# A change to a kernel

A Trainium2 kernel in raw Bass. Each change is traced through the code before it is run; then its result is given, and at the end why.

## The inputs

From the reference program:

~~~python
D_MODEL = 1024
BATCH = 1
SEQ = 512
DEPTH = 1
GRID_W = 64
ATT_HEADS = 8
ATT_KV_HEADS = 2
ATT_HEAD_DIM = 64
ATT_WIDTH = ATT_HEADS * ATT_HEAD_DIM
ATT_KV_WIDTH = ATT_KV_HEADS * ATT_HEAD_DIM
ROPE_AXIS_DIM = ATT_HEAD_DIM // 2
ROPE_THETA = 10000.0
Q_BLOCK = 128
HG_HEADS = 4
HG_F_DIM = 128
HG_I_DIM = 128
HG_F_WIDTH = HG_HEADS * HG_F_DIM
HG_WIDTH = HG_HEADS * HG_I_DIM
HG_CHUNK = 64
MIN_FORGET = 1e-6
N_BRANCHES = 2
N_EXPERTS = 16
EC_CAPACITY_FACTOR = 2
EXPERT_FF = 2048
NORM_EPS = 1e-6
IN_SPLITS = (ATT_WIDTH, ATT_KV_WIDTH, ATT_KV_WIDTH,
             HG_F_WIDTH, HG_F_WIDTH, HG_F_WIDTH,
             HG_WIDTH, HG_WIDTH,
             N_BRANCHES * D_MODEL)
IN_WIDTH = sum(IN_SPLITS)
D_MIX = D_MODEL
C_CONV = D_MIX // 2
C_POOL = D_MIX - C_CONV
CONV_HEADS = 8
CONV_WIDTH = 31
POOL_WINDOWS = (2, 4, 8, 16)
N_POOL_GROUPS = len(POOL_WINDOWS)
POOL_GROUP = C_POOL // N_POOL_GROUPS
D_IN = 2 * C_CONV + C_POOL
RMS_EPS = 1e-6
LN_EPS = 1e-5
def setup_inputs(seed=0):
    out = dict(first_inputs(seed))
    for name, value in second_inputs(seed + 1).items():
        if name != "x":
            out[name + "_2"] = value
    return out
def setup_inputs(seed=0):
    import zlib
    import numpy as np
    out = dict(_drawn_inputs(seed))
    spreads = {}
    factors = {'ada_b': 4.084,
     'norm_mix_w': 8.0,
     'norm_ffn_w': 7.7,
     'q_norm_w': 8.0,
     'k_norm_w': 8.0,
     'hg_norm_w': 8.0,
     'b_in_2': 57.424,
     'b_dw_2': 115.526,
     'ln_b_2': 200.0,
     'g_mix_2': 8.0,
     'ln_g_2': 64.0,
     's_pool_2': 8.0,
     'g_ffn_2': 8.0}
    for name, (base, spread) in spreads.items():
        noise = np.random.default_rng([zlib.crc32(name.encode()), seed]).standard_normal(out[name].shape)
        drawn = base * np.exp(spread * noise) if base else spread * noise
        out[name] = __import__('jax').numpy.asarray(drawn.astype(out[name].dtype))
    for name, factor in factors.items():
        out[name] = (out[name] * factor).astype(out[name].dtype)
    return out
~~~

## The kernel

This version passes the check below. Parts that the changes do not touch are left out, as marked.

~~~python
from contextlib import ExitStack
import numpy as np
import concourse.bass as bass
from concourse import mybir
F32 = mybir.dt.float32
ALU = mybir.AluOpType
ACT = mybir.ActivationFunctionType
AX = mybir.AxisListType.X
S, D, TC = 512, 1024, 4
KD = D // 128
NE, CAP, FF = 16, 64, 2048
EPS = 1e-6
LEVELS = (1, 2, 4, 8, 16, 32, 64)
WIN = (2, 4, 8, 16)
FT = 22
CST = {}
_o = 0
for _n, _w in (("ident", 128), ("ones", 128), ("tri", 128), ("bo64", 128), ("rot", 128), ("o128", 128),
               ("o512", 128), ("iota", 64), ("popc", 64), ("ropec", 512), ("ropes", 512), ("eps6", 1), ("eps5", 1),
               ("lev", 128 * 7)):
    CST[_n] = (_o, _w)
    _o += _w
NCST = _o
VEC = {}
_o = 0
for _n, _w in (("nmw", 8), ("nfw", 8), ("qn", 1), ("kn", 1), ("lb", 8), ("hgw", 1), ("bin", 12), ("wdw", 124),
               ("bdw", 4), ("lng", 4), ("lnb", 4), ("spool", 4), ("gmix", 8), ("gffn", 8), ("c", 8),
               ("wr", 128), ("wpool", 512)):
    VEC[_n] = (_o, _w)
    _o += _w
NVEC = _o
class Queue:
    def __init__(self, name):
        self.name, self.items, self.count, self.seen = name, [], 0, {}
    def wait(self, marks):
        for m in marks:
            if m is not None and self.seen.get(m[0], 0) < m[1]:
                self.seen[m[0]] = m[1]
                self.items.append(("wait", m))
    def do(self, fn, *marks):
        self.wait(marks)
        self.count += 1
        self.items.append(("inc", fn, (self.name, 1)))
        return (self.name, self.count)
    def quiet(self, fn, *marks):
        self.wait(marks)
        self.items.append(("run", fn))
    def dma(self, fn, sem, value, *marks):
        self.wait(marks)
        self.items.append(("inc", fn, (sem, 16)))
        return (sem, value)
    def emit(self, eng, sems):
        for it in self.items:
            if it[0] == "wait":
                eng.wait_ge(sems[it[1][0]], it[1][1])
            elif it[0] == "run":
                it[1](eng)
            else:
                it[1](eng).then_inc(sems[it[2][0]], it[2][1])
def build(nc, t, out):
    with ExitStack() as ctx:
        AR = 52800
        A = ctx.enter_context(nc.sbuf_tensor("arena", [128, AR], F32))
        PS = ctx.enter_context(nc.psum_tensor("ps", [128, 8, 512], F32))
        pe, dve, act, pool, sp = (Queue(n) for n in ("pe", "dve", "act", "pool", "sp"))
        dsems = {}
        def load(q, dst, src, sem, *marks):
            dsems[sem] = dsems.get(sem, 0) + 16
            return q.dma(lambda e: e.dma_start(dst, src), sem, dsems[sem], *marks)
        top = [0]
        def take(n):
            o = top[0]
            top[0] += n
            assert top[0] <= AR, top[0]
            return o
        def at(o, n):
            return A[:, o:o + n]
        def raw(o, dims):
            b = A[:, o:o + 1]
            return bass.AP(b.tensor, b.offset, [b.ap[0]] + [list(d) for d in dims])
        def bank(b, n=512, o=0):
            return PS[:, b, o:o + n]
        o_cst, o_vec = take(NCST), take(NVEC)
        def cst(n):
            return at(o_cst + CST[n][0], CST[n][1])
        def vec(n):
            return at(o_vec + VEC[n][0], VEC[n][1])
        def vcol(n, i):
            return at(o_vec + VEC[n][0] + i, 1)
        ident, ones, tri = cst("ident"), cst("ones"), cst("tri")
        sm = take(900)
        sm_top = [sm]
        def small(n):
            o = sm_top[0]
            sm_top[0] += n
            assert sm_top[0] <= sm + 900
            return o
        gate1_o, gate2_o = take(1024), take(1024)
        base = top[0]
        W = 2048
        NR0 = 6
        ring_o = [take(W) for _ in range(NR0)]
        work = top[0]
        chunks = []
        pos = [0]
        slots = list(range(NR0))
        last_user = {s: None for s in slots}
        slot_free = {s: () for s in slots}
        uses = {s: 0 for s in slots}
        class Chunk:
            pass
        def chunk(src, shape):
            c = Chunk()
            s = slots[pos[0] % len(slots)]
            pos[0] += 1
            parts = src if isinstance(src, list) else [src]
            uses[s] += len(parts)
            c.slot, c.prev, c.first = s, last_user[s], slot_free[s]
            last_user[s] = c
            c.released = None
            c.mark = (f"r{s}", 16 * uses[s])
            ap = at(ring_o[s], W)
            c.ap = ap.rearrange("p (k n) -> p k n", k=shape[0]) if shape[0] > 1 else ap
            n = shape[0] // len(parts)
            c.parts = [(c.ap if len(parts) == 1 else c.ap[:, n * i:n * i + n, :], v) for i, v in enumerate(parts)]
            chunks.append(c)
            return c
        def add_slot(o, marks):
            s = len(ring_o)
            ring_o.append(o)
            slots.append(s)
            last_user[s], uses[s], slot_free[s] = None, 0, tuple(marks)
        def col_chunk(w, n):
            return chunk(w[:, n * 256:(n + 1) * 256].rearrange("(k p) n -> p k n", p=128), (8, 256))
        m_cst = load(act, at(o_cst, NCST), t["cst"], "l_cst")
        m_vec = load(act, at(o_vec, NVEC), t["vec"], "l_vec")
        def reuse(lst):
            out = []
            for x in lst:
                out += list(x) if isinstance(x, list) else [x]
            return out
        bfree = {b: [] for b in range(8)}
        class Work:
            def __init__(self, start):
                self.o = start
            def take(self, n):
                o = self.o
                self.o += n
                assert self.o <= AR, self.o
                return o
        wk = Work(work)
        hT = wk.take(4096)
        QQ, KK = wk.take(2048), wk.take(2048)
        TTa, TTb = wk.take(2048), wk.take(1024)
        q0 = wk.take(1024)
        PT = wk.take(4096)
# ... lines 157 to 165 left out
        tmp = wk.take(2048)
        x_o, xs_o = QQ, PT
        assert PT + 4096 <= qT and QQ + 4096 <= PT
        acc_o, adab_o = tmp, PTa
        xv = t["x"].rearrange("b (c p) d -> p (b c) d", p=128)
        m_x = load(act, at(x_o, 4096).rearrange("p (c d) -> p c d", c=4), xv, "l_x")
        m_ab = load(act, A[0:1, adab_o:adab_o + 2048], t["ada_b"][:, 0:2048], "l_ab")
        csg, cact = small(8), small(8)
        a = act.do(lambda e: e.activation(at(csg, 8), vec("c"), ACT.Sigmoid), m_vec)
        m_c = dve.do(lambda e: e.tensor_tensor(at(cact, 8), at(csg, 8), vec("c"), ALU.mult), a, m_vec)
        lbe, lbr, lbs, lbv, oml = small(8), small(8), small(8), small(8), small(8)
        b = dve.do(lambda e: e.tensor_tensor(at(lbe, 8), vec("lb"), vec("lb"), ALU.subtract), m_vec)
        a = act.do(lambda e: e.activation(at(lbs, 8), at(lbe, 8), ACT.Exp), b)
        b = dve.do(lambda e: e.reciprocal(at(lbr, 8), at(lbs, 8)), a)
        b = dve.do(lambda e: e.tensor_tensor(at(lbs, 8), at(lbs, 8), at(lbr, 8), ALU.mult), b)
        b = dve.do(lambda e: e.tensor_tensor(at(lbv, 8), at(lbs, 8), at(lbs, 8), ALU.subtract), b)
        m_lb = dve.do(lambda e: e.tensor_scalar(at(oml, 8), at(lbv, 8), -1.0, 1.0, ALU.mult, ALU.add), b)
        def rms(x, xs, marks, free, scr, scr_marks):
            st = small(8)
            outm = []
            for c in range(TC):
                a = act.do(lambda e, c=c: e.activation(at(scr + 1024 * (c % 2), 1024), at(x + 1024 * c, 1024), ACT.Square,
                                                       scale=1.0 / 32, accum_out=at(st + c, 1)),
                           marks[c], *(scr_marks if c == 0 else ()))
                _, b = rsqrt(at(st + 4 + c, 1), at(st + c, 1), "eps6", a)
                outm.append(dve.do(lambda e, c=c: e.tensor_scalar(at(xs + 1024 * c, 1024), at(x + 1024 * c, 1024),
                                                                  at(st + 4 + c, 1), None, ALU.mult),
                                   b, *(free if c == 0 else ())))
            return outm
        def rsqrt(dst, src, eps, *marks):
            a = act.do(lambda e: e.activation(dst, src, ACT.Sqrt, bias=cst(eps)), *marks, m_cst)
            return a, dve.do(lambda e: e.reciprocal(dst, dst), a)
        def rsqrt_tile(dst, src, eps, *marks):
            a = act.do(lambda e: e.activation(dst, src, ACT.Ln, bias=cst(eps)), *marks, m_cst)
            return a, act.do(lambda e: e.activation(dst, dst, ACT.Exp, scale=-0.5), a)
        def turn(xs, marks, dst, scale, shift, sc_marks, free, banks):
            outm = []
            for k in range(KD):
                bk = banks[k % len(banks)]
                for c in range(TC):
                    f = lambda e, k=k, c=c, bk=bk: e.transpose(bank(bk, 128, 128 * c), at(xs + 1024 * c + 128 * k, 128), ident)
                    if c < TC - 1:
                        pe.quiet(f, m_cst, marks[c], *(bfree[bk] if c == 0 else ()))
                    else:
                        p = pe.do(f, m_cst, marks[c])
                fr = free if k == 0 else ()
                if k % 2 == 0:
                    m = dve.do(lambda e, k=k, bk=bk: e.tensor_scalar(
                        at(dst + 512 * k, 512), bank(bk), scale(k), shift(k) if shift else None, ALU.mult,
                        *((ALU.add,) if shift else ())), p, *sc_marks, *fr)
                elif shift:
                    m = act.do(lambda e, k=k, bk=bk: e.activation(at(dst + 512 * k, 512), bank(bk), ACT.Identity,
                                                                  bias=shift(k), scale=scale(k)), p, *sc_marks, *free)
                else:
                    m = act.do(lambda e, k=k, bk=bk: e.activation(at(dst + 512 * k, 512), bank(bk), ACT.Copy,
                                                                  scale=scale(k)), p, *sc_marks, *free)
                bfree[bk] = [m]
                outm.append(m)
            return outm
        ada_free = [None]
        ada_m = [None]
        def ada_steps(j, acc_o, *marks):
            for k in range(KD):
                c = chunk(t["ada_w"][k * 128:(k + 1) * 128, j * 2048:(j + 1) * 2048], (1, 2048))
                if k == 0:
                    m = dve.do(lambda e, c=c: e.tensor_scalar(at(acc_o, 2048), c.ap, at(cact, 1), None, ALU.mult),
                               c.mark, m_c, ada_free[0], *marks)
                else:
                    m = dve.do(lambda e, c=c, k=k: e.scalar_tensor_tensor(
                        out=at(acc_o, 2048), in0=c.ap, scalar=at(cact + k, 1), in1=at(acc_o, 2048),
                        op0=ALU.mult, op1=ALU.add), c.mark, m)
                c.released = ada_m[0] = m
                yield
        def ada_cols(acc_o, half, m, m_bias, bk, o):
            for i in range(8):
                n = half * 1024 + 128 * i
                pe.quiet(lambda e, n=n, i=i: e.matmul(bank(bk, 1, o + i), at(acc_o + n, 128), ones[:, 0:1], start=True, stop=False),
                         m, m_cst, *(bfree[bk] if i == 0 else ()))
                p = pe.do(lambda e, n=n, i=i: e.matmul(bank(bk, 1, o + i), A[0:1, adab_o + n:adab_o + n + 128],
                                                       A[0:1, o_cst + CST["ones"][0]:o_cst + CST["ones"][0] + 1],
                                                       start=False, stop=True), m_bias)
            return p
        def ada_row(acc_o, half, m, m_bias, dst):
            for i in range(2):
                n = half * 1024 + 512 * i
                bk = 2 + i
                pe.quiet(lambda e, n=n, bk=bk: e.matmul(bank(bk), ones, at(acc_o + n, 512), start=True, stop=False),
                         m, m_cst, *bfree[bk])
                p = pe.do(lambda e, n=n, bk=bk: e.matmul(bank(bk), A[0:1, o_cst + CST["ones"][0]:o_cst + CST["ones"][0] + 128],
                                                         A[0:1, adab_o + n:adab_o + n + 512], start=False, stop=True), m_bias)
                r = act.do(lambda e, i=i, bk=bk: e.activation(at(dst + 512 * i, 512), bank(bk), ACT.Copy), p)
                bfree[bk] = [r]
            return p, r
        def scale_shift(bk, o_sh, o_sc, p, wname):
            sh, sc = small(8), small(8)
            m1 = dve.do(lambda e: e.tensor_copy(at(sh, 8), bank(bk, 8, o_sh)), p)
            m2 = dve.do(lambda e: e.scalar_tensor_tensor(out=at(sc, 8), in0=bank(bk, 8, o_sc), scalar=1.0, in1=vec(wname),
                                                         op0=ALU.add, op1=ALU.mult), p, m_vec)
            bfree[bk] = [m2]
            return sh, sc, m2
        scr1 = ohg - 0
        m_xs = rms(x_o, xs_o, [m_x] * 4, (), oatt, ())
        for _ in ada_steps(0, acc_o):
            pass
        m_acc = ada_m[0]
        p = ada_cols(acc_o, 0, m_acc, m_ab, 7, 0)
        p = ada_cols(acc_o, 1, m_acc, m_ab, 7, 8)
        sh1, sc1, m_ss1 = scale_shift(7, 0, 8, p, "nmw")
        ada_free[0] = p
        m_hT = turn(xs_o, m_xs, hT, lambda k: at(sc1 + k, 1), lambda k: at(sh1 + k, 1), [m_ss1], (), [0, 1, 2, 3])
        hTk = lambda k: at(hT + 512 * k, 512)
        p_turn = (pe.name, pe.count)
        dbank = [0]
        def next_bank(banks):
            dbank[0] += 1
            return banks[dbank[0] % len(banks)]
        def dense_T(bk, c, j, rhs, marks, nk=8, off=0, release=True):
            for k in range(nk):
                f = lambda e, k=k: e.matmul(bank(bk), c.ap[:, off + k, 128 * j:128 * j + 128], rhs(k),
                                            start=(k == 0), stop=(k == nk - 1))
                mk = [c.mark, marks[k]] + (bfree[bk] if k == 0 else [])
                if k < nk - 1:
                    pe.quiet(f, *mk)
                else:
                    p = pe.do(f, *mk)
            if release:
                c.released = p
            return p
        def dense_tok(bk, c, tc, n, lhs, marks, o=0):
            for k in range(8):
                f = lambda e, k=k: e.matmul(bank(bk, n, o), lhs(k, tc), c.ap[:, k, 0:n], start=(k == 0), stop=(k == 7))
                mk = [c.mark, marks[k]] + (bfree[bk] if k == 0 else [])
                if k < 7:
                    pe.quiet(f, *mk)
                else:
                    p = pe.do(f, *mk)
            c.released = p
            return p
        hT_lhs = lambda k, tc: at(hT + 512 * k + 128 * tc, 128)
        w_in = t["w_in"]
        DB = [0, 1]
        tmp_free = {i: None for i in range(4)}
        ti = [0]
        def tmp_get():
            i = ti[0] % 4
            ti[0] += 1
            return i, tmp + 512 * i
        hg_free = {"QQ": [p_turn], "KK": [p_turn], "TTa": [p_turn], "TTb": [p_turn], "q0": [p_turn], "PT": [p_turn],
                   "V": [p_turn], "sgh": [p_turn]}
        st = {}
# ... lines 316 to 371 left out
        def level_mask(li):
            return raw(o_cst + CST["lev"][0] + 128 * li, [(0, 4), (1, 128)]).bitcast(mybir.dt.uint32)
# ... lines 374 to 474 left out
        def raw_ps(bk, o, dims):
            b = PS[:, bk, o:o + 1]
            return bass.AP(b.tensor, b.offset, [b.ap[0]] + [list(d) for d in dims])
        ohg_m = [None] * 4
        hgt = wk.take(1024)
        KC = wk.take(1024)
# ... lines 481 to 525 left out
        AB = [4, 5]
# ... lines 527 to 534 left out
                    def put(o, o2, r, g, q=q):
                        q_marks[q] = dve.do(lambda e: e.tensor_tensor(at(qT + 512 * q, 512), at(o, 512), at(o2, 512), ALU.add), r, g, p_turn)
                        return q_marks[q]
# ... lines 538 to 542 left out
            def put(o, o2, r, g):
                b = dve.do(lambda e: e.tensor_tensor(at(o2, 512), at(o, 512), at(o2, 512), ALU.add), r, g, p_turn)
                for kv in range(2):
                    for half in range(2):
                        m = act.do(lambda e, kv=kv, half=half: e.activation(
                            A[64 * half:64 * half + 64, kd + 512 * kv:kd + 512 * kv + 512],
                            A[64 * kv:64 * kv + 64, o2:o2 + 512], ACT.Copy), b)
                    kd_marks[kv] = m
                return m
# ... lines 552 to 568 left out
        def attention():
# ... lines 570 to 590 left out
            for n, (h, ic) in enumerate(steps):
# ... lines 592 to 595 left out
                P = Pb + 512 * (n % 2)
# ... lines 597 to 622 left out
        def weave(*gens, until=None):
            gens = [g if isinstance(g, tuple) else (g, 1) for g in gens]
            while gens:
                for g in list(gens):
                    for _ in range(g[1]):
                        try:
                            next(g[0])
                        except StopIteration:
                            gens.remove(g)
                            if g[0] is until:
                                return
                            break
        def seq(*gens):
            for g in gens:
                yield from g
# ... lines 638 to 643 left out
        MBK = [0, 1, 2, 3, 4, 5, 6, 7]
# ... lines 645 to 650 left out
        sh2, sc2 = small(8), small(8)
# ... lines 652 to 692 left out
        X = hT
        X = AR - 4096
        m_x2 = None
        res_t = PT
        def residual_out(w, lhs, marks, X, xm, gate, gate_m, tmps, t_free, banks):
            res = list(xm)
            for n in range(4):
                c = col_chunk(w, n)
                for h in range(2):
                    bk = next_bank(banks)
                    for tc in (2 * h, 2 * h + 1):
                        p = dense_tok(bk, c, tc, 256, lhs, marks, 256 * (tc % 2))
                    xa = raw(X + 2048 * h + 256 * n, [(1024, 2), (1, 256)])
                    pv = bank(bk).rearrange("p (a n) -> p a n", a=2)
                    if gate is None:
                        m = dve.do(lambda e, xa=xa, pv=pv: e.tensor_tensor(xa, xa, pv, ALU.add), p, *xm)
                        bfree[bk] = [m]
                    else:
                        i = (2 * n + h) % 2
                        ta = at(tmps + 512 * i, 512).rearrange("p (a n) -> p a n", a=2)
                        b = dve.do(lambda e, ta=ta, pv=pv, n=n: e.tensor_tensor(
                            ta, pv, raw(gate + 256 * n, [(0, 2), (1, 256)]), ALU.mult), p, gate_m, t_free[i])
                        bfree[bk] = [b]
                        m = dve.do(lambda e, xa=xa, ta=ta: e.tensor_tensor(xa, xa, ta, ALU.add), b, *xm)
                        t_free[i] = m
                    res[2 * h] = res[2 * h + 1] = m
            return res
        X = qT
        assert X + 4096 <= oatt
        m_x2 = load(act, at(X, 4096).rearrange("p (c d) -> p c d", c=4), xv, "l_x", *oatt_m, (pe.name, pe.count))
        mg_lhs = lambda k, tc: at(mg + 512 * k + 128 * tc, 128)
        m_X = residual_out(t["w_out"], mg_lhs, mg_m, X, [m_x2] * 4, gate1_o, m_g1, PT, [mg_m[7], mg_m[7]], [0, 1, 2, 3, 4, 5])
        p_wout = (pe.name, pe.count)
        w1 = Work(hT)
        xs2 = w1.take(4096)
        h2T = w1.take(4096)
        assert w1.o <= X
        m_xs2 = rms(X, xs2, m_X, [p_wout], oatt, [p_wout])
        m_h2 = turn(xs2, m_xs2, h2T, lambda k: at(sc2 + k, 1), lambda k: at(sh2 + k, 1), [m_sc2, m_sh2], [p_wout], [0, 1, 2, 3])
        lg, aff, rst = small(64), small(64), small(16)
        for tc in range(TC):
            for k in range(KD):
                f = lambda e, tc=tc, k=k: e.matmul(bank(4, 16, 16 * tc), at(h2T + 512 * k + 128 * tc, 128),
                                                   at(o_vec + VEC["wr"][0] + 16 * k, 16), start=(k == 0), stop=(k == 7))
                if k < 7:
                    pe.quiet(f, m_h2[k], *bfree[4])
                else:
                    p = pe.do(f, m_h2[k])
        p_lg = p
        r3 = lambda o: at(o, 64).rearrange("p (c e) -> p c e", c=4)
        r16 = lambda o: raw(o, [(1, 4), (0, 16)])
        b = dve.do(lambda e: e.tensor_reduce(at(rst, 4), bank(4, 64).rearrange("p (c e) -> p c e", c=4), AX, ALU.max), p)
        b = dve.do(lambda e: e.tensor_tensor(r3(lg), bank(4, 64).rearrange("p (c e) -> p c e", c=4), r16(rst), ALU.subtract), b)
        bfree[4] = [b]
        a = act.do(lambda e: e.activation(at(lg, 64), at(lg, 64), ACT.Exp), b)
        b = dve.do(lambda e: e.tensor_reduce(at(rst + 4, 4), r3(lg), AX, ALU.add), a)
        b = dve.do(lambda e: e.reciprocal(at(rst + 8, 4), at(rst + 4, 4)), b)
        m_aff = dve.do(lambda e: e.tensor_tensor(r3(aff), r3(lg), r16(rst + 8), ALU.mult), b)
        w2 = Work(X + 4096)
        affT, wkT, m8, mskT = w2.take(512), w2.take(512), small(8), small(64)
        for tc in range(TC):
            f = lambda e, tc=tc: e.transpose(PS[0:16, 5, 128 * tc:128 * tc + 128], at(aff + 16 * tc, 16), ident)
            if tc < 3:
                pe.quiet(f, m_aff, *bfree[5], *m_xs2)
            else:
                p = pe.do(f)
        m = dve.do(lambda e: e.tensor_copy(A[0:16, affT:affT + 512], PS[0:16, 5, :]), p, *m_xs2)
        bfree[5] = [m]
        for r in range(CAP // 8):
            src = affT if r % 2 == 0 else wkT
            dst = wkT if r % 2 == 0 else affT
            m = dve.do(lambda e, src=src: e.max(A[0:16, m8:m8 + 8], A[0:16, src:src + 512]), m)
            m = dve.do(lambda e, src=src, dst=dst: e.match_replace(A[0:16, dst:dst + 512], A[0:16, m8:m8 + 8],
                                                                   A[0:16, src:src + 512], -1.0), m)
# ... lines 767 to 775 left out
        bfree[5] = [m_msk]
# ... lines 777 to 787 left out
        bfree[4] = [b]
# ... lines 789 to 793 left out
        w2 = Work(X + 4096)
        xeT = [w2.take(512), w2.take(512)]
        hidT = [w2.take(1024), w2.take(1024)]
        YE = w2.take(1024)
        OH = [w2.take(256), w2.take(256)]
        OHW = w2.take(512)
        OHWT = w2.take(512)
# ... lines 801 to 851 left out
        def combine(ym):
            for tc in range(TC):
                for dh in range(2):
                    bk = 6 + dh
                    p = pe.do(lambda e, tc=tc, dh=dh, bk=bk: e.matmul(
                        bank(bk), at(OHWT + 128 * tc, 128), at(YE + 512 * dh, 512), start=True, stop=True),
                        one_hot["T"], *ym, *bfree[bk])
                    xa = at(X + 1024 * tc + 512 * dh, 512)
                    m = dve.do(lambda e, xa=xa, bk=bk: e.tensor_tensor(xa, xa, bank(bk), ALU.add), p, *m_xs2)
                    bfree[bk] = [m]
                    m_X[tc] = m
            return p
        gather(0)
        ym = pending = None
        for ex in range(NE):
# ... lines 867 to 922 left out
            if z == 0:
                ym = []
            for dh in range(2):
                ym.append(dve.do(lambda e, dh=dh, z=z: e.tensor_tensor(
                    A[64 * z:64 * z + 64, YE + 512 * dh:YE + 512 * dh + 512], PS[64 * dh:64 * dh + 64, 4, :],
                    A[64 * dh:64 * dh + 64, gate2_o + 512 * dh:gate2_o + 512 * dh + 512], ALU.mult),
                    p, ye_free, m_g2, *route_end))
            bfree[4] = ym[-1:]
# ... lines 931 to 934 left out
        ex_end = [p_ex, m_X[3], ym[-1], (dve.name, dve.count), (act.name, act.count)]
        del slots[NR0:]
        extra = [last_user[s] for s in range(NR0, len(ring_o))]
        extra_m = [c.released for c in extra if c is not None]
        end = ex_end + extra_m
        xnT = xs2
        w1 = Work(xnT + 4096)
        U = w1.take(4 * 542)
        cv = w1.take(2048)
        yT_conv = w1.take(2048)
        tp = w1.take(2048)
        assert w1.o <= X
        w2 = Work(X + 4096)
        psb = w2.take(2048 + 64)
        yT_pool = w2.take(2048)
        gf_o = gate1_o
        m_gf = load(act, at(gf_o, 1024), bass.AP(t["g_final_2"].tensor, t["g_final_2"].offset, [[0, 128], [1, 1024]]), "l_gf", *end)
        xsn = xnT + 4096 - 4096
        xs3 = U
        assert xs3 + 4096 <= tp
        m_xs = rms(X, xs3, m_X, end, tp, end)
        m_xn = turn(xs3, m_xs, xnT, lambda k: vcol("gmix", k), None, [m_vec], end, [0, 1, 2, 3])
        p_t = (pe.name, pe.count)
        xn = lambda k: at(xnT + 512 * k, 512)
        pads = dve.do(lambda e: e.memset(raw(U, [(542, 4), (1, 30)]), 0.0), p_t)
        padp = dve.do(lambda e: e.memset(raw(psb, [(528, 4), (1, 16)]), 0.0), *end)
        u_m = [None] * 4
        tfree = [p_t, p_t, p_t, p_t]
        tn_ = [0]
        def tget():
            i = tn_[0] % 4
            tn_[0] += 1
            return i, tp + 512 * i
        def second_in():
            for n in range(2):
                cg = col_chunk(t["w_in_2"], 2 + n)
                ca = col_chunk(t["w_in_2"], n)
                for j in range(2):
                    ti_ = 2 * n + j
                    bg = next_bank([0, 1, 2, 3])
                    p = dense_T(bg, cg, j, xn, m_xn)
                    i, o = tget()
                    a = act.do(lambda e, bg=bg, o=o, ti_=ti_: e.activation(at(o, 512), bank(bg), ACT.Sigmoid, bias=vcol("bin", 4 + ti_)),
                               p, tfree[i])
                    bfree[bg] = [a]
                    ba = next_bank([0, 1, 2, 3])
                    p = dense_T(ba, ca, j, xn, m_xn)
                    u_m[ti_] = dve.do(lambda e, ba=ba, o=o, ti_=ti_: e.scalar_tensor_tensor(
                        out=at(U + 542 * ti_ + 30, 512), in0=bank(ba), scalar=vcol("bin", ti_), in1=at(o, 512),
                        op0=ALU.add, op1=ALU.mult), p, a, p_t)
                    bfree[ba] = [u_m[ti_]]
                    tfree[i] = u_m[ti_]
                    yield
            for n in range(2):
                c = col_chunk(t["w_in_2"], 4 + n)
                for j in range(2):
                    g = 2 * n + j
# ... lines 992 to 1036 left out
        def conv():
# ... lines 1038 to 1041 left out
            for i in range(3):
# ... lines 1043 to 1045 left out
                NP = 12 if i == 0 else 0
# ... lines 1047 to 1064 left out
            for k in range(31):
                p = pe.do(lambda e, k=k: e.matmul(bank(6), at(DG + 128 * k, 128), at(U + 542 * 3 + k, 512),
                                                  start=(k == 0), stop=(k == 30)), u_m[3], pads, dg[k], *bfree[6])
            cv_m[3] = act.do(lambda e: e.activation(at(cv + 1536, 512), bank(6), ACT.Identity, bias=vcol("bdw", 3)), p, p_t)
            bfree[6] = [cv_m[3]]
            yield
# ... lines 1071 to 1074 left out
        DG = w1.take(31 * 128)
        assert w1.o <= X
        weave(second_in(), conv())
        for i in range(4):
# ... lines 1079 to 1081 left out
        for i in range(4):
            d_m.append(dve.do(lambda e, i=i: e.tensor_tensor(at(cv + 512 * i, 512), at(cv + 512 * i, 512), bank(4), ALU.subtract), p))
            s_m.append(act.do(lambda e, i=i: e.activation(at(tp + 512 * i, 512), at(cv + 512 * i, 512), ACT.Square), d_m[i], *tfree, *pt_free))
        bfree[4] = [d_m[-1]]
        for i in range(4):
            p = pe.do(lambda e, i=i: e.matmul(bank(5), cst("o512"), at(tp + 512 * i, 512), start=(i == 0), stop=(i == 3)), s_m[i], *bfree[5])
        rs = U
        a2, m = rsqrt_tile(at(rs, 512), bank(5), "eps5", p, *cv_m)
        bfree[5] = [a2]
        for i in range(4):
            b = dve.do(lambda e, i=i: e.tensor_tensor(at(cv + 512 * i, 512), at(cv + 512 * i, 512), at(rs, 512), ALU.mult), m, s_m[i])
            y_m[i] = act.do(lambda e, i=i: e.activation(at(yT_conv + 512 * i, 512), at(cv + 512 * i, 512), ACT.Silu,
                                                        bias=vcol("lnb", i), scale=vcol("lng", i)), b, p_t)
        y_lhs = lambda k, tc: at((yT_conv + 512 * k if k < 4 else yT_pool + 512 * (k - 4)) + 128 * tc, 128)
        m_X = residual_out(t["w_out_2"], y_lhs, y_m, X, m_X, None, None, None, None, [0, 1, 2, 3, 6, 7])
        p_o2 = (pe.name, pe.count)
        end2 = [p_o2, (act.name, act.count), (dve.name, dve.count)]
        xs4 = X + 4096
        hid_o = xnT + 4096
        scr = xs4 + 4096
        m_xs = rms(X, xs4, m_X, end2, scr, end2)
        m_xn = turn(xs4, m_xs, xnT, lambda k: vcol("gffn", k), None, [m_vec], end2, [0, 1, 2, 3])
        p_t = (pe.name, pe.count)
        assert hid_o + FT * 512 + 2048 <= X
        tq = hid_o + FT * 512
        tqf = [None] * 4
        hm = [None] * FT
        for n in range(FT // 2):
            cg = col_chunk(t["w_gate_2"], n)
            cu = col_chunk(t["w_up_2"], n)
            for j in range(2):
                f_ = 2 * n + j
                o = tq + 512 * (f_ % 4)
                bg = next_bank([0, 1, 2, 3])
                p = dense_T(bg, cg, j, xn, m_xn)
                a = act.do(lambda e, bg=bg, o=o: e.activation(at(o, 512), bank(bg), ACT.Silu), p, tqf[f_ % 4], *end2)
                bfree[bg] = [a]
                bu = next_bank([0, 1, 2, 3])
                p = dense_T(bu, cu, j, xn, m_xn)
                hm[f_] = dve.do(lambda e, bu=bu, o=o, f_=f_: e.tensor_tensor(at(hid_o + 512 * f_, 512), at(o, 512), bank(bu), ALU.mult),
                                p, a, p_t)
                bfree[bu] = [hm[f_]]
                tqf[f_ % 4] = hm[f_]
        for n in range(FT // 2):
            c = chunk(t["w_down_2"][n * 256:(n + 1) * 256, :].rearrange("(k p) n -> p k n", p=128), (2, 1024))
            for k in range(2):
                f_ = 2 * n + k
                for tc in range(TC):
                    for dh in range(2):
                        f = lambda e, c=c, k=k, f_=f_, tc=tc, dh=dh: e.matmul(
                            bank(2 * tc + dh), at(hid_o + 512 * f_ + 128 * tc, 128), c.ap[:, k, 512 * dh:512 * dh + 512],
                            start=(f_ == 0), stop=(f_ == FT - 1))
                        if (k, tc, dh) == (1, 3, 1) or f_ == FT - 1:
                            p = pe.do(f, c.mark, hm[f_], *(bfree[2 * tc + dh] if f_ == 0 else ()))
                            if f_ == FT - 1:
                                st["dn", tc, dh] = p
                        else:
                            pe.quiet(f, c.mark, hm[f_], *(bfree[2 * tc + dh] if f_ == 0 else ()))
            c.released = p
        fin = small(8)
        so = xnT
        ov = out.rearrange("b (c p) d -> p (b c) d", p=128)
        p_last = p
        for tc in range(TC):
            for dh in range(2):
                xa = at(X + 1024 * tc + 512 * dh, 512)
                m = dve.do(lambda e, xa=xa, tc=tc, dh=dh: e.tensor_tensor(xa, xa, bank(2 * tc + dh), ALU.add), st["dn", tc, dh], m_X[tc])
            a = act.do(lambda e, tc=tc: e.activation(at(so + 1024 * tc, 1024), at(X + 1024 * tc, 1024), ACT.Square, scale=1.0 / 32,
                                                     accum_out=at(fin + tc, 1)), m, hm[FT - 1])
            _, b = rsqrt(at(fin + 4 + tc, 1), at(fin + tc, 1), "eps6", a)
            b = dve.do(lambda e, tc=tc: e.scalar_tensor_tensor(out=at(so + 1024 * tc, 1024), in0=at(X + 1024 * tc, 1024),
                                                               scalar=at(fin + 4 + tc, 1), in1=at(gf_o, 1024),
                                                               op0=ALU.mult, op1=ALU.mult), b, m_gf)
            load(act, ov[:, tc, :], at(so + 1024 * tc, 1024), "l_out", b)
        act.wait([("l_out", 64)])
        for c in chunks:
            marks = list(c.first) + ([c.prev.released] if c.prev is not None else [])
            for dst, src in c.parts:
                sp.dma(lambda e, dst=dst, src=src: e.dma_start(dst, src), c.mark[0], c.mark[1], *marks)
        sems = {n: ctx.enter_context(nc.semaphore(n)) for n in
                ["pe", "dve", "act", "pool"] + list(dsems) + [f"r{s}" for s in range(len(ring_o))]}
        block = ctx.enter_context(nc.Block())
        @block.sync
        def _(e):
            sp.emit(e, sems)
        @block.scalar
        def _(e):
            act.emit(e, sems)
        @block.vector
        def _(e):
            dve.emit(e, sems)
        @block.gpsimd
        def _(e):
            pool.emit(e, sems)
        @block.tensor
        def _(e):
            pe.emit(e, sems)
# ... lines 1179 to 1181 left out
    def put(n, v):
        c[:, CST[n][0]:CST[n][0] + CST[n][1]] = v
# ... lines 1184 to 1202 left out
    where = np.stack([(tok // 64).astype(f), (tok % 64).astype(f)])
# ... lines 1204 to 1212 left out
_BIG = ["ada_w", "w_in", "w_branch_att", "w_branch_hg", "w_out", "w_exp_gate", "w_exp_up", "w_exp_down",
        "w_in_2", "w_out_2", "w_gate_2", "w_up_2", "w_down_2"]
def kernel(**inputs):
# ... lines 1216 to 1219 left out
    for n in _BIG:
        arrays[n] = g[n].reshape(g[n].shape[1:])
    def cols(a, k):
        return np.ascontiguousarray(a).reshape(k, 128).T
    parts = {
# ... lines 1225 to 1237 left out
    for n, a in arrays.items():
        feed[f"in_{n}"] = a
        t[n] = nc.dram_tensor(f"in_{n}", a.shape, mybir.dt.from_np(a.dtype), kind="ExternalInput").ap()
    out = nc.dram_tensor("out_0", (1, S, D), F32, kind="ExternalOutput").ap()
# ... lines 1242 to 1245 left out
~~~

## The check

Each version is built for the chip and then run in the instruction-level simulator with its race detector on. The run must end, and the outputs must be finite and agree with the reference within bounds. A version can fail by a data race, a semaphore race, a deadlock, NaN or inf, wrong values, a read of memory that it has not written, or a refusal by the build. The simulator fills memory that was never written with NaN and refuses most reads of bytes that still belong to an earlier tile.

## Change 1, to the kernel above

~~~diff
--- before.py
+++ after.py
@@ -3,10 +3,12 @@
 import concourse.bass as bass
 from concourse import mybir
 F32 = mybir.dt.float32
+F32R = mybir.dt.float32r
 ALU = mybir.AluOpType
 ACT = mybir.ActivationFunctionType
 AX = mybir.AxisListType.X
 S, D, TC = 512, 1024, 4
+BASE = 16512
 KD = D // 128
 NE, CAP, FF = 16, 64, 2048
 EPS = 1e-6
@@ -59,8 +61,8 @@
                 it[1](eng).then_inc(sems[it[2][0]], it[2][1])
 def build(nc, t, out):
     with ExitStack() as ctx:
-        AR = 52800
-        A = ctx.enter_context(nc.sbuf_tensor("arena", [128, AR], F32))
+        AR = 52992
+        A = nc.alloc_sbuf_tensor_at("arena", [128, AR], F32, offset=BASE)
         PS = ctx.enter_context(nc.psum_tensor("ps", [128, 8, 512], F32))
         pe, dve, act, pool, sp = (Queue(n) for n in ("pe", "dve", "act", "pool", "sp"))
         dsems = {}
@@ -75,6 +77,8 @@
             return o
         def at(o, n):
             return A[:, o:o + n]
+        def part(name, o, n, dtype=F32R):
+            return nc.alloc_sbuf_tensor_at(name, [128, n], dtype, offset=BASE + 4 * o)
         def raw(o, dims):
             b = A[:, o:o + 1]
             return bass.AP(b.tensor, b.offset, [b.ap[0]] + [list(d) for d in dims])
@@ -95,6 +99,7 @@
             sm_top[0] += n
             assert sm_top[0] <= sm + 900
             return o
+        take(-top[0] % 8)
         gate1_o, gate2_o = take(1024), take(1024)
         base = top[0]
         W = 2048
@@ -140,6 +145,9 @@
                 out += list(x) if isinstance(x, list) else [x]
             return out
         bfree = {b: [] for b in range(8)}
+        def split(src, hi, lo, *marks, free=()):
+            a = act.do(lambda e: e.activation(hi, src, ACT.Copy), *marks, *free)
+            return dve.do(lambda e: e.tensor_tensor(lo, src, hi.bitcast(F32), ALU.subtract), a, *marks, *free)
         class Work:
             def __init__(self, start):
                 self.o = start
@@ -1096,50 +1104,103 @@
         m_X = residual_out(t["w_out_2"], y_lhs, y_m, X, m_X, None, None, None, None, [0, 1, 2, 3, 6, 7])
         p_o2 = (pe.name, pe.count)
         end2 = [p_o2, (act.name, act.count), (dve.name, dve.count)]
-        xs4 = X + 4096
-        hid_o = xnT + 4096
-        scr = xs4 + 4096
+        hid_o = work
+        tq = hid_o + FT * 512
+        XH = part("xh", tq + 2048, 4096)
+        assert tq + 2048 + 4096 <= X
+        w2 = Work(X + 4096)
+        wo = w2.take(8192)
+        WH = [part(f"wh{i}", wo + 4096 * i, 2048) for i in range(2)]
+        WL = [part(f"wl{i}", wo + 4096 * i + 2048, 2048) for i in range(2)]
+        XL = part("xl", w2.take(4096), 4096)
+        ring = part("ring", ring_o[0], NR0 * W, F32)
+        hidf = part("hidf", hid_o, FT * 512, F32)
+        xs4, scr, xnT = wo, wo + 4096, hid_o
         m_xs = rms(X, xs4, m_X, end2, scr, end2)
         m_xn = turn(xs4, m_xs, xnT, lambda k: vcol("gffn", k), None, [m_vec], end2, [0, 1, 2, 3])
         p_t = (pe.name, pe.count)
-        assert hid_o + FT * 512 + 2048 <= X
-        tq = hid_o + FT * 512
+        m_x3 = [split(hidf[:, 512 * k:512 * k + 512], XH[:, 512 * k:512 * k + 512], XL[:, 512 * k:512 * k + 512], m_xn[k], free=end2)
+                for k in range(KD)]
+        w_free = [[p_t, *m_xs], [p_t, *m_xs]]
+        wn = [0]
+        def split_chunk(c):
+            i = wn[0] % 2
+            wn[0] += 1
+            m = c.released = split(ring[:, W * c.slot:W * c.slot + W], WH[i][:, :], WL[i][:, :], c.mark, free=w_free[i])
+            return i, m
+        def dense_3(bk, i, m, j):
+            for k in range(KD):
+                o, x = 256 * k + 128 * j, slice(512 * k, 512 * k + 512)
+                pe.quiet(lambda e, o=o, x=x, k=k: e.matmul(bank(bk), WH[i][:, o:o + 128], XH[:, x], start=(k == 0), stop=False),
+                         m, m_x3[k], *(bfree[bk] if k == 0 else ()))
+                pe.quiet(lambda e, o=o, x=x: e.matmul(bank(bk), WH[i][:, o:o + 128], XL[:, x], start=False, stop=False))
+                f = lambda e, o=o, x=x, k=k: e.matmul(bank(bk), WL[i][:, o:o + 128], XH[:, x], start=False, stop=(k == KD - 1))
+                if k < KD - 1:
+                    pe.quiet(f)
+                else:
+                    p = pe.do(f)
+            w_free[i] = [p]
+            return p
+        def down_chunk(n):
+            return chunk(t["w_down_2"][n * 256:(n + 1) * 256, :].rearrange("(k p) n -> p k n", p=128), (2, 1024))
         tqf = [None] * 4
         hm = [None] * FT
+        gate_w, up_w = [split_chunk(col_chunk(t[n], 0)) for n in ("w_gate_2", "w_up_2")]
         for n in range(FT // 2):
-            cg = col_chunk(t["w_gate_2"], n)
-            cu = col_chunk(t["w_up_2"], n)
+            sg_m = [None] * 2
             for j in range(2):
                 f_ = 2 * n + j
                 o = tq + 512 * (f_ % 4)
-                bg = next_bank([0, 1, 2, 3])
-                p = dense_T(bg, cg, j, xn, m_xn)
-                a = act.do(lambda e, bg=bg, o=o: e.activation(at(o, 512), bank(bg), ACT.Silu), p, tqf[f_ % 4], *end2)
-                bfree[bg] = [a]
-                bu = next_bank([0, 1, 2, 3])
-                p = dense_T(bu, cu, j, xn, m_xn)
-                hm[f_] = dve.do(lambda e, bu=bu, o=o, f_=f_: e.tensor_tensor(at(hid_o + 512 * f_, 512), at(o, 512), bank(bu), ALU.mult),
-                                p, a, p_t)
-                bfree[bu] = [hm[f_]]
+                bk = next_bank([0, 1, 2, 3])
+                p = dense_3(bk, *gate_w, j)
+                sg_m[j] = act.do(lambda e, bk=bk, o=o: e.activation(at(o, 512), bank(bk), ACT.Silu), p, tqf[f_ % 4], *end2)
+                bfree[bk] = [sg_m[j]]
+            gate_w = split_chunk(col_chunk(t["w_gate_2"], n + 1) if n + 1 < FT // 2 else down_chunk(0))
+            for j in range(2):
+                f_ = 2 * n + j
+                o = tq + 512 * (f_ % 4)
+                bk = next_bank([0, 1, 2, 3])
+                p = dense_3(bk, *up_w, j)
+                hm[f_] = dve.do(lambda e, bk=bk, o=o, f_=f_: e.tensor_tensor(at(hid_o + 512 * f_, 512), at(o, 512), bank(bk), ALU.mult),
+                                p, sg_m[j], p_t, m_x3[-1])
+                bfree[bk] = [hm[f_]]
                 tqf[f_ % 4] = hm[f_]
+            up_w = split_chunk(col_chunk(t["w_up_2"], n + 1) if n + 1 < FT // 2 else down_chunk(1))
+        h_free = [p, p]
+        down_w = [gate_w, up_w]
+        def hid_parts(n):
+            o = 2048 * (n % 2)
+            return XH[:, o:o + 1024], XH[:, o + 1024:o + 2048]
+        mh_next = split(hidf[:, 0:1024], *hid_parts(0), hm[1], free=[p])
         for n in range(FT // 2):
-            c = chunk(t["w_down_2"][n * 256:(n + 1) * 256, :].rearrange("(k p) n -> p k n", p=128), (2, 1024))
+            i, m = down_w[n % 2]
+            z = n % 2
+            HH, HL = hid_parts(n)
+            mh = mh_next
+            if n + 1 < FT // 2:
+                mh_next = split(hidf[:, 1024 * n + 1024:1024 * n + 2048], *hid_parts(n + 1), hm[2 * n + 3], free=[h_free[1 - z]])
             for k in range(2):
                 f_ = 2 * n + k
                 for tc in range(TC):
-                    for dh in range(2):
-                        f = lambda e, c=c, k=k, f_=f_, tc=tc, dh=dh: e.matmul(
-                            bank(2 * tc + dh), at(hid_o + 512 * f_ + 128 * tc, 128), c.ap[:, k, 512 * dh:512 * dh + 512],
-                            start=(f_ == 0), stop=(f_ == FT - 1))
-                        if (k, tc, dh) == (1, 3, 1) or f_ == FT - 1:
-                            p = pe.do(f, c.mark, hm[f_], *(bfree[2 * tc + dh] if f_ == 0 else ()))
-                            if f_ == FT - 1:
-                                st["dn", tc, dh] = p
-                        else:
-                            pe.quiet(f, c.mark, hm[f_], *(bfree[2 * tc + dh] if f_ == 0 else ()))
-            c.released = p
+                    o = slice(512 * k + 128 * tc, 512 * k + 128 * tc + 128)
+                    for q, (l, w) in enumerate(((HH, WH), (HH, WL), (HL, WH))):
+                        for dh in range(2):
+                            f = lambda e, i=i, k=k, f_=f_, tc=tc, dh=dh, o=o, l=l, w=w, q=q: e.matmul(
+                                bank(2 * tc + dh), l[:, o], w[i][:, 1024 * k + 512 * dh:1024 * k + 512 * dh + 512],
+                                start=(f_ == 0 and q == 0), stop=(f_ == FT - 1 and q == 2))
+                            mk = [m, mh] + (bfree[2 * tc + dh] if f_ == 0 and q == 0 else [])
+                            if q == 2 and ((k, tc, dh) == (1, 3, 1) or f_ == FT - 1):
+                                p = pe.do(f, *mk)
+                                if f_ == FT - 1:
+                                    st["dn", tc, dh] = p
+                            else:
+                                pe.quiet(f, *mk)
+            w_free[i] = [p]
+            h_free[z] = p
+            if n + 2 < FT // 2:
+                down_w[z] = split_chunk(down_chunk(n + 2))
         fin = small(8)
-        so = xnT
+        so = hid_o
         ov = out.rearrange("b (c p) d -> p (b c) d", p=128)
         p_last = p
         for tc in range(TC):
~~~

### Trace

1. Hunks in order.
   - Names `F32R` and `BASE = 16512` are added.
   - The arena `A` moves from the context allocator to `alloc_sbuf_tensor_at` at byte 16512, and `AR` grows from 52800 to 52992 floats.
   - `part` makes named aliases of arena bytes.
   - `take(-top[0] % 8)` aligns `gate1_o` and all that follows.
   - `split` writes a float32r high part on ScalarE and the remainder on VectorE.
   - The last gated FFN is rewritten: new `XH`, `XL`, `WH`, `WL`, `ring`, `hidf`; three matmuls per product; `hid_o` moves to `work`; `so` moves to `hid_o`; `dense_3` uses banks 0-3, and the down product uses banks 0-7.

2. Does the arena fit? 52992·4 = 211968 bytes, plus 16512 is 228480. The Trainium skill on SBUF gives 224 KiB active, 229376 bytes, with 16 KiB of it reserved for DMA descriptors. The start at 16512 lies past 16384, so 896 bytes remain at the top and 128 between scratch and arena.

3. Do the layout asserts hold?
   - The constants are 128·7 + 64·2 + 512·2 + 2 + 896 = 2946.
   - The vectors sum to 843, giving 3789. With `sm` the top is 4689, the pad is 7, so `gate1_o` = 4696.
   - After the gates the top is 6744. Six slots of 2048 make `work` = 19032, a multiple of 8.
   - The old assert was `hid_o + FT * 512 + 2048 <= X` with `hid_o = xnT + 4096`, and `xnT` = `xs2` = `hT` = `work`: 4096 + 11264 + 2048 = 17408. The new one is 11264 + 2048 + 4096 = 17408, the same bound, so it holds.
   - The upper side needs `X + 4096 + 8192 + 4096 <= 52992`, so X ≤ 36608, while the lower bound is 36440. The takes in front of `qT` are left out, so the exact X cannot be formed. If 1024 floats sit between `PT`'s end and `qT`, X is 36440 and the end is 52824, above the old `AR` and below the new one. This fits the raised constant, but it is inferred.

4. `xnT` is rebound, and `xn = lambda k: at(xnT + 512 * k, 512)` is evaluated only at emit time. Could `second_in`'s matmuls read a wrong place? The new value is `hid_o` = `work`, and the old one was `xs2`, the first take of `Work(hT)`, with `hT` the first take of `Work(work)`. They are equal, so the late binding is harmless.

5. Old contents under the new buffers.
   - `XH` covers work+13312 to work+17408, over `DG` (13432 to 17400 relative), whose last readers are conv matmuls. The splits into it pass `free=end2`, which holds PE, ScalarE and VectorE counts after `residual_out`.
   - `xs4` covers `psb` and `yT_pool`; `residual_out`'s matmuls precede `p_o2`.
   - `XL` lies at X+12288 upward, over old expert buffers or extra slots. Those are retired through `end`, which ScalarE and VectorE waited for earlier.

6. `WH[0]` and `WL[0]` lie on `xs4`, `WH[1]` on `scr`. `w_free` starts as `[p_t, *m_xs]` for both. `p_t` follows every transpose that reads `xs4`; each `m_xs` follows the `rsqrt` that follows the Square into `scr`. All the old accesses are finished.

7. Inside `split`: ScalarE waits for marks and free; VectorE waits for `a`, then subtracts `hi.bitcast(F32)`. The returned VectorE mark therefore covers both writes and both reads of `src`. `c.released` takes that mark, so the SP refill cannot overtake either reader. Copy and subtract on SBUF are legal on their engines. Matmul operands are float32r on both sides, written under their float32r names; fp32r weights are loaded by the matmul itself. The simulator's width for float32r is not stated; the remainder term covers a reduced width, and full width would leave a zero remainder.

8. Input split: `m_x3[k]` waits for `m_xn[k]` and reads `hidf` at 512k, which is `xnT`. `hm[0]` overwrites that region only after `m_x3[-1]`, the last VectorE subtraction, which itself follows the last ScalarE copy. No read of the input remains.

9. The gate and up loop by hand. Initially gate 0 takes weight pair 0 and up 0 pair 1.
   - n=0: gates j=0,1 use two banks, then `split_chunk` for gate 1 has `wn`=2, pair 0, and waits for `w_free[0]`, the last gate matmul. Ups use the other two banks, then up 1 has `wn`=3, pair 1.
   - n=5 repeats this with the same parity, since two splits occur per trip.
   - n=10: gate becomes down chunk 0 (`wn`=22, pair 0), up becomes down chunk 1 (pair 1).
   - Each bank's first matmul waits for `bfree`. `tq` slots go 0,1 then 2,3, guarded by `tqf`.
   - Queue cycle? ScalarE runs silu, silu, copy gate 1; VectorE runs subtract gate 1, hm, hm. The copy waits only for gate matmuls already queued and for a DMA whose slot was released six chunks earlier. PE's up matmuls need the older split. No cycle forms.

10. Indices: `ring[:, W * c.slot ...]` needs slots 0-5, and `del slots[NR0:]` ran earlier; `ring_o` is contiguous. Column chunks are laid 256k + 128j, matching `o`. Down chunks are 1024k + 512dh, matching the rhs slice.

11. The down loop.
    - Hidden pair 0 goes into `XH[0:2048]` after `p`, the last up matmul, so `XH` as input is dead.
    - n=0: pair 1 goes to `XH[2048:4096]`, waiting for `hm[3]` and `h_free[1]`.
    - n=1: pair 2 overwrites half 0 after `h_free[0]`, the end of n=0. Down chunk 2 reuses weight pair 0 after `w_free[0]`.
    - n=10: no further splits. Its chunk was split at the end of n=8, and its hidden half at n=9 into half 0 after `h_free[0]` from n=8.
    - PE at trip n depends only on splits queued before it, so no deadlock.

12. PSUM accumulation: each bank gets start only at `f_`=0, q=0 and stop at `f_`=21, q=2. The eight groups occupy eight separate banks, so no `first_mm` clears another group, as the Trainium skill on PSUM warns of. Banks 0-7 are waited for through `bfree` at that first matmul. `st["dn", tc, dh]` is the last q=2 matmul, and the final reads take other banks than those still being written.

13. Tail: `so = hid_o` now overwrites hidden data. The Square waits for `m`, a VectorE add after the bank's final matmul. Those matmuls waited for the last hidden split, so all hidden reads by either engine are over. `X` is untouched by the new buffers.

14. Names `i`, `m`, `z`, `bk` are rebound in the outer scope. Printed lambdas bind theirs by default arguments, and `dense_3` and `split` use their own call scopes. Omitted lambdas of `conv`, `gather` and the expert loop cannot be checked.

15. Weighing: no ordering hole appears. The riskiest new access is the reuse of `XH` for hidden halves, closed by `free=[h_free[1 - z]]`. What remains open is the unseen position of `qT` and the builder's treatment of aliased allocations. The forecast is a pass.

Verdict before the run: it passes the check (chance of passing: 86 in 100).

### Result

The version read memory that it had not written, or went out of bounds.

~~~text
RuntimeError: Attempt to read data for sbuf tensor hidf_57 (id: 14) accessed memory that's potentially conflicting with
  - arena_49 (line 65, 
~~~

## Trying a fix

The message, cut after "line 65,", refuses a read through `hidf_57` of bytes that `arena_49` holds. `hidf` is a second allocation over `hid_o`, but `turn` writes there through `at(dst + 512 * k, 512)`, an `A` view, with `dst` equal to `xnT` = `hid_o`. The `m_x3` splits then read those bytes as `hidf`, which has written nothing. The semaphores order the accesses; the owner differs. The line `hidf = part(...)` set this off. The hidden splits repeat the slip, and so does `ring`: the DMAs fill `at(ring_o[s], W)`. A repair must read under the writing name, so both aliases give way to `at(...)`. The float32r buffers stay, since `split` writes them and the matmuls read them under the same names.

~~~diff
--- before.py
+++ after.py
@@ -1114,11 +1114,9 @@
         WL = [part(f"wl{i}", wo + 4096 * i + 2048, 2048) for i in range(2)]
         XL = part("xl", w2.take(4096), 4096)
-        ring = part("ring", ring_o[0], NR0 * W, F32)
-        hidf = part("hidf", hid_o, FT * 512, F32)
         xs4, scr, xnT = wo, wo + 4096, hid_o
         m_xs = rms(X, xs4, m_X, end2, scr, end2)
         m_xn = turn(xs4, m_xs, xnT, lambda k: vcol("gffn", k), None, [m_vec], end2, [0, 1, 2, 3])
         p_t = (pe.name, pe.count)
-        m_x3 = [split(hidf[:, 512 * k:512 * k + 512], XH[:, 512 * k:512 * k + 512], XL[:, 512 * k:512 * k + 512], m_xn[k], free=end2)
+        m_x3 = [split(at(hid_o + 512 * k, 512), XH[:, 512 * k:512 * k + 512], XL[:, 512 * k:512 * k + 512], m_xn[k], free=end2)
                 for k in range(KD)]
         w_free = [[p_t, *m_xs], [p_t, *m_xs]]
@@ -1127,5 +1125,5 @@
             i = wn[0] % 2
             wn[0] += 1
-            m = c.released = split(ring[:, W * c.slot:W * c.slot + W], WH[i][:, :], WL[i][:, :], c.mark, free=w_free[i])
+            m = c.released = split(at(ring_o[c.slot], W), WH[i][:, :], WL[i][:, :], c.mark, free=w_free[i])
             return i, m
         def dense_3(bk, i, m, j):
@@ -1172,5 +1170,5 @@
             o = 2048 * (n % 2)
             return XH[:, o:o + 1024], XH[:, o + 1024:o + 2048]
-        mh_next = split(hidf[:, 0:1024], *hid_parts(0), hm[1], free=[p])
+        mh_next = split(at(hid_o, 1024), *hid_parts(0), hm[1], free=[p])
         for n in range(FT // 2):
             i, m = down_w[n % 2]
@@ -1179,5 +1177,5 @@
             mh = mh_next
             if n + 1 < FT // 2:
-                mh_next = split(hidf[:, 1024 * n + 1024:1024 * n + 2048], *hid_parts(n + 1), hm[2 * n + 3], free=[h_free[1 - z]])
+                mh_next = split(at(hid_o + 1024 * n + 1024, 1024), *hid_parts(n + 1), hm[2 * n + 3], free=[h_free[1 - z]])
             for k in range(2):
                 f_ = 2 * n + k
~~~

Every split source is now read under `A`, the name that wrote it, at the same offsets and widths. Waits, counts and space are unchanged. `XH`, `XL`, `WH` and `WL` are written in full under their own names before they are read, and the arena reads none of those bytes afterwards. What remains is whether such a write takes over bytes that the arena wrote earlier, and the accuracy of the three float32r products, both hidden so far. A pass is likely. Chance of passing: 80 in 100.

The patched version was refused by the build.

~~~text
DOES NOT COMPILE: (TensorTensor: I-3668)Source Kernel "kernel:"File "kernel.py",line 150 [INTERNAL_ERROR] [NCC_IBIR228] State buffer allocation failed: total size of tensors that need to be allocated in state buffer to execute I-3668 exceeds state buffer per-partition capacity.
Total accessed bytes per partition: 244744
Tensor details:
arena_49: 211968 Bytes per Partition and total of: 27131904 Bytes in SB
xh_50: 16384 Bytes per Partition and total of: 2097152 Bytes in SB
xl_55: 16384 Bytes per Partition and total of: 2097152 Bytes in SB
SB partition size: 229376
[cut]
~~~

### A second try, on top of the first

The run stops in the build, so the read fault is neither confirmed nor refuted; the first patch fell short. The build counts every allocation an instruction names at full size, aliased or not. The subtraction in `split` now names the arena, 211968 bytes, and `xh_50` and `xl_55`, 16384 each: 244736, 8 below the printed 244744, above 229376. `hidf` had kept that sum small. Only the `m_x3` splits are too large: ring splits name the arena with `WH[i]` and `WL[i]`, 8192 each, 228352 in all, and hidden splits name the arena with `XH` alone, also 228352. A repair must keep the arena as source and shrink the named buffers. Halves of 2048 floats for `XH` and `XL` give 228352; each `XH` half is one hidden pair's space.

~~~diff
--- before.py
+++ after.py
@@ -1107,5 +1107,5 @@
         hid_o = work
         tq = hid_o + FT * 512
-        XH = part("xh", tq + 2048, 4096)
+        XH = [part(f"xh{i}", tq + 2048 + 2048 * i, 2048) for i in range(2)]
         assert tq + 2048 + 4096 <= X
         w2 = Work(X + 4096)
@@ -1113,10 +1113,11 @@
         WH = [part(f"wh{i}", wo + 4096 * i, 2048) for i in range(2)]
         WL = [part(f"wl{i}", wo + 4096 * i + 2048, 2048) for i in range(2)]
-        XL = part("xl", w2.take(4096), 4096)
+        XL = [part(f"xl{i}", w2.take(2048), 2048) for i in range(2)]
         xs4, scr, xnT = wo, wo + 4096, hid_o
         m_xs = rms(X, xs4, m_X, end2, scr, end2)
         m_xn = turn(xs4, m_xs, xnT, lambda k: vcol("gffn", k), None, [m_vec], end2, [0, 1, 2, 3])
         p_t = (pe.name, pe.count)
-        m_x3 = [split(at(hid_o + 512 * k, 512), XH[:, 512 * k:512 * k + 512], XL[:, 512 * k:512 * k + 512], m_xn[k], free=end2)
+        m_x3 = [split(at(hid_o + 512 * k, 512), XH[k // 4][:, 512 * (k % 4):512 * (k % 4) + 512],
+                      XL[k // 4][:, 512 * (k % 4):512 * (k % 4) + 512], m_xn[k], free=end2)
                 for k in range(KD)]
         w_free = [[p_t, *m_xs], [p_t, *m_xs]]
@@ -1129,9 +1130,9 @@
         def dense_3(bk, i, m, j):
             for k in range(KD):
-                o, x = 256 * k + 128 * j, slice(512 * k, 512 * k + 512)
-                pe.quiet(lambda e, o=o, x=x, k=k: e.matmul(bank(bk), WH[i][:, o:o + 128], XH[:, x], start=(k == 0), stop=False),
+                o, x = 256 * k + 128 * j, slice(512 * (k % 4), 512 * (k % 4) + 512)
+                pe.quiet(lambda e, o=o, x=x, k=k: e.matmul(bank(bk), WH[i][:, o:o + 128], XH[k // 4][:, x], start=(k == 0), stop=False),
                          m, m_x3[k], *(bfree[bk] if k == 0 else ()))
-                pe.quiet(lambda e, o=o, x=x: e.matmul(bank(bk), WH[i][:, o:o + 128], XL[:, x], start=False, stop=False))
-                f = lambda e, o=o, x=x, k=k: e.matmul(bank(bk), WL[i][:, o:o + 128], XH[:, x], start=False, stop=(k == KD - 1))
+                pe.quiet(lambda e, o=o, x=x, k=k: e.matmul(bank(bk), WH[i][:, o:o + 128], XL[k // 4][:, x], start=False, stop=False))
+                f = lambda e, o=o, x=x, k=k: e.matmul(bank(bk), WL[i][:, o:o + 128], XH[k // 4][:, x], start=False, stop=(k == KD - 1))
                 if k < KD - 1:
                     pe.quiet(f)
@@ -1168,6 +1169,5 @@
         down_w = [gate_w, up_w]
         def hid_parts(n):
-            o = 2048 * (n % 2)
-            return XH[:, o:o + 1024], XH[:, o + 1024:o + 2048]
+            return XH[n % 2][:, 0:1024], XH[n % 2][:, 1024:2048]
         mh_next = split(at(hid_o, 1024), *hid_parts(0), hm[1], free=[p])
         for n in range(FT // 2):
~~~

The largest sum in any split falls to 228352 bytes, 1024 below the capacity, and the 8 uncounted bytes fit in that margin. Addresses, waits and the three products stay the same, since `k // 4` picks the half and `512 * (k % 4)` the place in it. The simulator has not yet judged reads under the arena's name, nor whether writes to the aliases take over the bytes, nor the accuracy. Those weigh moderately; a pass is more likely than not. Chance of passing: 77 in 100.

The patched version passed the check.

The pass shows that the build accepts a sum of 228352 bytes, that writes under the float32r names take over the arena's bytes, and that the products stay within the bounds. The patched version was not run on a chip. Addresses, waits and arithmetic are as before, so the read fault is quieted by naming alone; the halves meet the build's limit. The second try says that a repair must keep the arena as source, which is too strong: short named pieces, written and read under one name, could meet both rules as well. The `ring` edit was not tested alone.

## Why change 1 failed

Two rules decide the case, and they pull against each other. The first comes from the message and the stated check: in most reads, bytes are read under the tensor that wrote them, whatever the addresses and waits. The second comes from the build's refusal: the SBUF tensors that one instruction accesses are summed at their full sizes, even where they cover the same bytes, and the sum has to fit the partition.

Before the change the printed SBUF accesses all went through `A`. Writer and reader shared one name, and the arena was the one SBUF allocation in each sum. Separate names for the split sources broke the first rule; a return to `A` for the sources alone broke the second until `XH` and `XL` were halved.

On the read fault, only the checker objects: both names give address `BASE + 4 * o`, and the split waits on `m_xn[k]`, so a chip would read the right floats.

The trace in hindsight. Step 8 went wrong. It says the split "reads `hidf` at 512k, which is `xnT`", and rests on equal addresses and on the wait for `m_xn[k]`. The order is right, but who wrote the bytes under the name `hidf` was never asked.

Step 7 made this very check for the float32r operands, "written under their float32r names", and left out `src`, which is read under the fresh names `hidf` and `ring` that nothing writes. Step 10 tested `ring` for slot range and contiguity only. Step 11 passed the hidden splits without asking under which name `hm` had been written. Step 15 listed "the builder's treatment of aliased allocations" as open, yet the check's statement about bytes of an earlier tile already bore on it, and it named the reuse of `XH` as the riskiest new access, which it was not.

Step 2 adds up the arena alone. The sum of all tensors that one instruction names was not formed; it was not what failed here, but it refused the first patch.

Step 5 says that `xs4` covers `yT_pool`; its last 64 floats lie under `scr` instead, which `end2` guards as well.

To carry over. When a change lays newly named tensors over an existing allocation, list each read of the shared bytes, under the new name or the old, with the last instruction that wrote them, and see that it wrote under the name that reads; equal addresses and a correct semaphore wait do not satisfy this simulator. Then add up the full sizes of the SBUF tensors that each instruction names, since the build counts overlapping ones separately.
